# A change to a kernel

A Trainium2 kernel in raw Bass. Each change is traced through the code before it is run; then its result is given, and at the end why.

## The inputs

From the reference program:

~~~python
D_MODEL = 1024
BATCH = 1
SEQ = 256
DEPTH = 2
DEC_BATCH = 8
DEC_SEQ = 4
PAST_LEN = 1024
PAGE_SIZE = 128
N_EVEN = (DEPTH + 1) // 2
N_ODD = DEPTH // 2
H_A = 8
D_A = 64
Q_BLOCK = 128
MIX_A = H_A * D_A
H_B = 4
DK_B = 128
DV_B = 128
CONV_W = 4
DELTA_CHUNK = 64
CONV_DIM = H_B * (2 * DK_B + DV_B)
MIX_B = H_B * DV_B
MIX_EVEN = MIX_A + MIX_B
EVEN_WIDTHS = (MIX_A, MIX_A, MIX_A, H_A, CONV_DIM, H_B, H_B, MIX_B)
EVEN_PROJ = MIX_A * 3 + H_A + CONV_DIM + 2 * H_B + MIX_B
D_C = 2 * D_MODEL
H_C = 8
GD_C = D_C // H_C
CHUNK_C = 128
N_GROUPS = 4
EXPERTS_PER_GROUP = 8
N_EXPERTS = N_GROUPS * EXPERTS_PER_GROUP
TOP_K_INNER = 2
D_EXPERT = 256
EPS = 1e-6
kernel_name = 'fox_deltanet_gmlp_hmoe_step'
~~~

The reference program's inputs, by name, type and shape:

~~~text
x_prompt: float32 [1, 256, 1024]
x_sample: float32 [8, 4, 1024]
cache_k: float32 [1, 80, 128, 8, 64]
cache_v: float32 [1, 80, 128, 8, 64]
cache_logf: float32 [1, 80, 128, 8]
state_delta: float32 [1, 8, 4, 128, 128]
state_conv: float32 [1, 8, 3, 1536]
page_table: int32 [8, 8]
norm_mix: float32 [2, 1024]
norm_ffn: float32 [2, 1024]
norm_final: float32 [1024]
w_in_even: float32 [1, 1024, 3600]
w_out_even: float32 [1, 1024, 1024]
fox_forget_bias: float32 [1, 8]
dn_conv_w: float32 [1, 4, 1536]
dn_a_log: float32 [1, 4]
dn_dt_bias: float32 [1, 4]
dn_norm_w: float32 [1, 128]
w_in_odd: float32 [1, 1024, 4096]
gm_ln_w: float32 [1, 2048]
gm_ln_b: float32 [1, 2048]
gm_spatial_w: float32 [1, 8, 128, 128]
gm_spatial_b: float32 [1, 8, 128]
w_out_odd: float32 [1, 2048, 1024]
moe_router_group: float32 [2, 1024, 4]
moe_router_expert: float32 [2, 1024, 32]
moe_w_gate: float32 [2, 32, 1024, 256]
moe_w_up: float32 [2, 32, 1024, 256]
moe_w_down: float32 [2, 32, 256, 1024]
~~~

## The kernel

This version passes the check below. Parts that the changes do not touch are left out, as marked.

~~~python
from contextlib import ExitStack
import concourse.bass as bass
from concourse import mybir
F32 = mybir.dt.float32
I32 = mybir.dt.int32
ALU = mybir.AluOpType
ACT = mybir.ActivationFunctionType
AX = mybir.AxisListType
P = 128
D = 1024
KD = D // P
TP, NB, QS = 256, 8, 4
TS = NB * QS
T = TP + TS
# ... lines 15 to 19 left out
HB, DB = 4, 128
# ... lines 21 to 25 left out
NG, EG = 4, 8
NE = NG * EG
DE = 256
FT = DE // P
EC = 32
CS = 2 * EC
QE = P // EC
ECODE = 512
NOWHERE = 1.0e6
QC = D // 4
ROUNDS = (TP + TS) // EC
NQ = NE // QE
# ... lines 38 to 40 left out
MSLOTS, RSLOTS = 3 * QE, 18
UNIT = 2048
EVEN_UNITS, ODD_UNITS, MOE_UNITS = 18, 24, MSLOTS * NQ
X_TURN = 2
X_EXPERT = QE * X_TURN + QE - 1
SWAPPABLE = QE * X_TURN
DC = 2048
NU = DC // P
HC = 8
SEMS = """x_loaded small_loaded rest_loaded pagetab_loaded ss_done rms_done h_ready hT_ps hT_dve hT_act
 first_ps fz_copied   fz_ln
 proj_ps proj_done w_used kv_ps kv_copied    cs27 cst_done cw_done
  conv_raw conv_done
 pa_s_ps pa_max pa_exp pa_p pa_pt_ps pa_pt pa_o_ps pa_o
# ... lines 55 to 65 stand in the diff
def build(nc, t):
    ctx = ExitStack()
    with ctx:
        def sb(name, shape, dt=F32):
            return ctx.enter_context(nc.sbuf_tensor(name, shape, dt))
        s = Named({n: ctx.enter_context(nc.semaphore(n)) for n in SEMS})
        s_w = [ctx.enter_context(nc.semaphore(f"w_slot{i}")) for i in range(RSLOTS)]
        s_k = [ctx.enter_context(nc.semaphore(f"k_slot{i}")) for i in range(4)]
        s_v = [ctx.enter_context(nc.semaphore(f"v_quad{i}")) for i in range(2)]
        ps = ctx.enter_context(nc.psum_tensor("ps", [P, 8, 512], F32))
# ... lines 76 to 89 left out
        code = sb("code", [P, QE * EC])
        pcode = sb("pcode", [P, NQ])
        turn_of = sb("turn_of", [P, NQ])
        esr = sb("esr", [P, NE])
        osel = sb("osel", [P, EC + 1])
# ... lines 95 to 102 left out
        perm = sb("perm", [1, NE], I32)
# ... lines 104 to 111 left out
        ss, rms, rr, epsb = col(0, 15), col(15, 15), col(30, 15), col(45)
# ... lines 113 to 189 left out
        osr = wk(4096, T)
# ... lines 191 to 206 left out
        M = (RSLOTS - SLOTS) * UNIT
        rt = wk(M, 3, 320)
        pwT = wk(M + 1344, 2, T)
        spb = wk(M + 1920, 4, T)
        lgT = wk(M + 1920, T)
        av = wk(M + 3072, 2, DE)
        avT = wk(M + 3584, 2, FT, P)
        ysb = wk(M + 4096, D)
# ... lines 215 to 244 left out
        oh12, moved = (rt[:, :, o:o + 2 * NE].rearrange("p t (a e) -> p t a e", a=2) for o in (148, 84))
# ... lines 246 to 265 left out
            return ring[:, oslot(j), :].rearrange("p (c d) -> p c d", c=2)
        RL = MOE_UNITS // MSLOTS
        SEQ = [("unit", u) for u in range(MOE_UNITS)]
        in_slot = [[w for p, w in enumerate(SEQ) if p % RSLOTS == sl] for sl in range(RSLOTS)]
        def place(what):
            sl = SEQ.index(what) % RSLOTS
            return sl, in_slot[sl].index(what)
# ... lines 273 to 278 stand in the diff
            return MSLOTS * q + (QE + j if isinstance(r, int) and q in APART else 2 * j + 1)
        def slot_loads(sl, layer):
            own = len(in_slot[sl]) + ((ROUNDS - 1) * RL if sl < MSLOTS else 0)
            if sl >= SLOTS:
                return layer * own
            return len(range(sl, EVEN_UNITS, SLOTS)) + layer * (own + ODD_UNITS // SLOTS)
        def wait_even(eng, u):
            eng.wait_ge(s_w[u % SLOTS], 16 * (u // SLOTS + 1))
        def wait_odd(eng, j):
            eng.wait_ge(s_w[oslot(j)], 16 * (slot_loads(oslot(j), 1) - ODD_UNITS // SLOTS + j // SLOTS + 1))
        def wait_first(eng, layer, what):
            sl, i = place(what)
            eng.wait_ge(s_w[sl], 16 * (slot_loads(sl, layer) + i + 1))
        def wait_moe(eng, layer, r, u):
            if isinstance(r, int):
                wait_first(eng, layer, ("unit", u))
            else:
                sl = u % MSLOTS
                eng.wait_ge(s_w[sl], 16 * (slot_loads(sl, layer) + len(in_slot[sl]) - RL + u // MSLOTS + 1) + r * (16 * RL))
        def more(eng, layer):
            eng.wait_ge(s.flag_ready, layer + 1)
            return eng.value_load(flag[0:1, layer:layer + 1], min_val=0, max_val=1)
# ... lines 301 to 303 left out
        def skip_rounds(eng):
            for sm_, per in ((s.g_ps, KD * NQ), (s.gu_ps, NQ), (s.t_ps, NQ), (s.dn_ps, NQ), (s.o_ps, 5 * NQ),
                             (s.xga, 4 * NQ), (s.xgd, 4 * NQ), (s.at_ev, NQ), (s.silu, NQ), (s.act, NQ),
# ... lines 307 to 309 left out
            eng.wait_ge(s.p_chain, PC - 1)
            eng.sem_inc(s.p_chain, (ROUNDS - 1) * PC + 1)
# ... lines 312 to 359 left out
        def row_bank(k):
            return 5 + k % 3
        block = ctx.enter_context(nc.Block())
        @block.sync
        def _(sp):
# ... lines 365 to 378 left out
            def load(sl, src):
                sp.dma_start(ring[:, sl, :].rearrange("p (a b) -> p a b", a=src.shape[1]) if len(src.shape) == 3
                             else ring[:, sl, :], src).then_inc(s_w[sl], 16)
# ... lines 382 to 397 left out
            def place_of(u, r=0):
                q, j = u // MSLOTS, u % MSLOTS
                if j >= 2 * QE:
                    return QE * q + j - 2 * QE
                return QE * q + [w for w in range(QE) if u in (gate_no(r, q, w), up_no(r, q, w))][0]
            def moe_load(layer, r, u, which=None):
                j = u % MSLOTS
                e = place_of(u, r)
                gates = [gate_no(r, u // MSLOTS, w) for w in range(QE)]
# ... lines 407 to 417 stand in the diff
                    .then_inc(s.wu_half if hf else s_w[sl], 16)
            def first_free(layer, u):
# ... lines 420 to 426 stand in the diff
                    sp.wait_ge(s.dn_ps, past(layer, 0, NQ, q + 1))
                if place_of(old) == X_EXPERT:
                    sp.wait_ge(s.hot_ps, 4 * layer + (2 if j < 2 * QE else 3))
            def round_free(layer, r, u):
                q, j = u // MSLOTS, u % MSLOTS
                if j == 0:
                    sp.wait_ge(s.gu_ps, past(layer, r, NQ, q))
                if j == 2 * QE or u == 0:
                    sp.wait_ge(s.dn_ps, past(layer, r, NQ, q))
            def first_loads(layer):
                for u in range(RSLOTS, MOE_UNITS):
                    if u == MSLOTS * X_TURN:
                        sp.wait_ge(s.flag_ready, layer + 1)
                    which = None
                    if u >= MSLOTS * X_TURN:
                        which = sp.value_load(perm[0:1, place_of(u):place_of(u) + 1], min_val=0, max_val=NE - 1)
                    first_free(layer, u)
                    if u < MOE_UNITS - 2 * QE:
                        moe_load(layer, 0, u, which)
                    elif u < MOE_UNITS - QE:
                        up_half(layer, u, which, 0)
                    else:
                        if u == MOE_UNITS - QE:
# ... lines 450 to 458 stand in the diff
                sp.wait_ge(s.gu_ps, past(0, r, NQ, NQ))
                for j in (0, 1, 6, 7):
                    odd_load(j)
                sp.wait_ge(s.dn_ps, past(0, r, NQ, NQ))
                for j in range(2, 6):
                    odd_load(j)
            def final_weights(r):
                sp.wait_ge(s.gu_ps, past(1, r, NQ, NQ))
# ... lines 467 to 473 left out
            for l in range(2):
                rest.append((wr[:, l, :, 0:NG], t["moe_router_group"][l].rearrange("(p k) g -> p k g", k=KD)))
                rest.append((wr[:, l, :, NG:NG + NE], t["moe_router_expert"][l].rearrange("(p k) g -> p k g", k=KD)))
# ... lines 477 to 512 left out
            for layer in range(2):
# ... lines 514 to 535 left out
                with sp.Else():
                    for sl in range(MSLOTS):
                        wait_first(sp, layer, in_slot[sl][-1])
                        sp.sem_inc(s_w[sl], 16 * (ROUNDS - 1) * RL)
# ... lines 540 to 556 left out
        def _(pool):
# ... lines 558 to 613 left out
            for grp in range(2):
                with pool.Fori(0, 4) as bl:
                    for pg in range(NPAGE):
                        page = pool.value_load(ptab[0:1, bass.ds(bl * NPAGE + (grp * 32 + pg), 1)], min_val=0,
                                               max_val=cl.shape[0] - 1)
# ... lines 619 to 652 left out
        def _(pe):
# ... lines 654 to 739 left out
            for c in range(28):
# ... lines 741 to 758 left out
                if c >= 25:
                    if c == 25:
                        pe.wait_ge(s.dl_rms, 2)
# ... lines 762 to 1070 left out
            def o_prompt(h):
                b = ps[:, 6 + h % 2, :]
                if h >= 2:
                    pe.wait_ge(s.dl_o, h - 1)
# ... lines 1075 to 1077 left out
                mm(b[:, P:TP], Sp[:, 0, h, :], cv[:, h, P:TP], start=False, stop=False, skip_group_check=True)
            def o_sample(h):
                o, hs = ps[:, 6 + h % 2, TP:T], slice(TS * h, TS * (h + 1))
                mm(o, q4[hs, :], ident[hs, hs], start=False, stop=False, skip_group_check=True)
                mm(o, v4[hs, :], dq4[hs, :], start=False, stop=True, skip_group_check=True).then_inc(s.dl_o_ps, 1)
# ... lines 1083 to 1090 left out
            def broadcast(h):
                mm(ps[:, (5, 6, 7, 5)[h], 0:T], norm_row(h), osr[:, :], start=True,
                   stop=True).then_inc(s.dl_oss_ps, 1)
            def state_change(j):
                q, h = j // HB, j % HB
                if j >= 2:
                    pe.wait_ge(s.dl_su, j - 1)
                hs = slice(TS * h, TS * (h + 1))
                mm(ps[:, 6 + j % 2, :], k4[hs, :], vexp[hs, 4 * q:4 * q + 4, :], start=True,
                   stop=True).then_inc(s.dl_su_ps, 1)
            pe.wait_ge(s.dl_st_out, 1)
            out_proj(0, 0)
            pe.wait_ge(s.dl_osq, 1)
# ... lines 1104 to 1110 stand in the diff
            pe.wait_ge(s.dl_mixed, 3)
            broadcast(3)
            pe.wait_ge(s.dl_vexp, NB)
            state_change(0)
            state_change(1)
            pe.wait_ge(s.dl_mixed, HB)
            out_proj(2, 0)
# ... lines 1118 to 1124 left out
            def moe(layer, n):
# ... lines 1126 to 1155 left out
                def round_(r, part, ask=None):
                    def W(sm_, per, n):
                        pe.wait_ge(sm_, past(layer, r, per, n))
                    first = isinstance(r, int)
                    def gather(q, ks):
                        for k in ks:
# ... lines 1162 to 1175 left out
                            last.then_inc(s.g_ps, 1)
                    def gate_up(q, ks):
# ... lines 1178 to 1182 left out
                        for k in ks:
                            W((s.xgd, s.xga)[k % 2], 4 * NQ, 4 * q + k // 2 + 1)
                            for j in range(QE):
                                sl = moe_slot(r, MSLOTS * q + 2 * j)
# ... lines 1187 to 1189 left out
                        if KD - 1 in ks:
                            last.then_inc(s.gu_ps, 1)
                    def gate_part(q, ks, part):
                        if 0 in ks:
                            for j in range(QE):
                                wait_moe(pe, layer, r, (gate_no, up_no)[part](r, q, j))
                            if q >= 2 and part == 0:
                                W(s.act, NQ, q - 1)
                        elif q == NQ - 1 and part == 1:
                            pe.wait_ge(s.wu_half, 16 * QE * (layer + 1))
                        for k in ks:
                            if part == 0:
                                W((s.xgd, s.xga)[k % 2], 4 * NQ, 4 * q + k // 2 + 1)
                            for j in range(QE):
                                sl = moe_slot(r, (gate_no, up_no)[part](r, q, j))
# ... lines 1205 to 1207 left out
                        if KD - 1 in ks and part == 1:
                            last.then_inc(s.gu_ps, 1)
                        elif KD - 1 in ks and q == 0:
                            last.then_inc(s.part_ps, 1)
                    def spread():
                        pe.wait_ge(s.meta_rdy, 2 * layer + 2)
                        rows_taken(1)
                        for a, src in enumerate((sp1, sp2, w1, w2)):
                            for i in range(3):
                                last = tr(ps[:, (5, 6, 7, 2)[a], P * i:P * (i + 1)], bc(src[:, i, :], [P, P]), ident[:, :])
                            last.then_inc(s.spb_ps, 1)
                    def act_turn(q):
                        W(s.act, NQ, q + 1)
                        if q:
                            W(s.at_ev, NQ, q)
                        for f in range(FT):
                            last = tr(ps[:, 2, P * f:P * (f + 1)], av[:, q % 2, f::FT], ident[:, :])
                        last.then_inc(s.t_ps, 1)
                    def down(q):
                        for j in range(QE):
                            wait_moe(pe, layer, r, MSLOTS * q + 2 * QE + j)
                        W(s.at_ev, NQ, q + 1)
                        if q:
                            W(s.y_ev, 2 * NQ, 2 * q)
                        for f in range(FT):
                            for hf in range(2):
                                for j in range(QE):
                                    w = ring[:, moe_slot(r, MSLOTS * q + 2 * QE + j), :].rearrange("p (c d) -> p c d", c=2)
# ... lines 1236 to 1274 stand in the diff
                        if q == NQ - 3:
                            W(s.xgd, 4 * NQ, 4 * NQ)
                        elif q:
                            W(s.xadd, 5 * NQ, 5 * q)
                        for qr in range(4):
                            last = mm(ps[TS * qr:TS * (qr + 1), row_bank(0), 0:QC], pwT[:, q % 2, TP:T],
                                      ysb[:, QC * qr:QC * (qr + 1)], start=True, stop=True)
                        last.then_inc(s.o_ps, 1)
                        for j in range(1, 5):
                            i, hf = (j - 1) // 2, (j - 1) % 2
                            if q == NQ - 3 and j == 1:
                                W(s.xga, 4 * NQ, 4 * NQ)
                            if j >= 3:
                                W(s.xadd, 5 * NQ, 5 * q + j - 2)
                            mm(ps[:, row_bank(j), :], pwT[:, q % 2, P * i:P * (i + 1)], ysb[:, 512 * hf:512 * (hf + 1)],
                               start=True, stop=True).then_inc(s.o_ps, 1)
                    def rows_taken(q):
                        W(s.xgd, 4 * NQ, 4 * (q + 1))
                        W(s.xga, 4 * NQ, 4 * (q + 1))
                    def hot_in():
                        pe.wait_ge(s.hot_dve, 3 * layer + 1)
# ... lines 1296 to 1298 left out
                        last.then_inc(s.hot_ps, 1)
                    def hot_gate_up():
                        sl, n_ = place(("unit", MSLOTS * X_TURN + 2 * (X_EXPERT % QE)))[0], DE // QE
# ... lines 1302 to 1306 left out
                        last.then_inc(s.hot_ps, 1)
                    def hot_down():
                        pe.wait_ge(s.hot_dve, 3 * layer + 2)
# ... lines 1310 to 1315 left out
                        last.then_inc(s.hot_ps, 1)
                    def hot_out():
                        rows_taken(X_TURN + 3)
                        pe.wait_ge(s.hot_act, 3 * layer + 3)
# ... lines 1320 to 1325 left out
                        for j in range(QE):
                            js = slice(EC * j, EC * (j + 1))
                            last = mm(ps[js, 3, 0:QC], hot_pT[js, TP:T], hot_y[js, :], start=True, stop=True)
                        last.then_inc(s.hot_ps, 1)
                    def turn(q):
                        if q:
# ... lines 1332 to 1335 left out
                            if first and q == NQ - 1:
# ... lines 1337 to 1341 left out
                            if first and q == X_TURN:
                                hot_gate_up()
                                pe.wait_ge(s.hot_act, 3 * layer + 1)
                            if first and q == X_TURN + 1:
                                pe.wait_ge(s.hot_act, 3 * layer + 3)
                            if first and q == X_TURN + 3:
                                pe.wait_ge(s.hot_dve, 3 * layer + 3)
                            if q < NQ - 2:
                                out_rows(q - 1)
                            act_turn(q)
                            if q < NQ - 2:
                                gather(q + 1, range(KD))
                        else:
                            gather(1, range(3))
# ... lines 1356 to 1365 stand in the diff
                            spread()
                        if first and q == X_TURN - 1:
                            hot_in()
                        if first and q == X_TURN:
                            hot_down()
                        if first and q == X_TURN + 2:
                            hot_out()
                    if part == "turns":
                        for k in range(KD):
                            gather(0, (k,))
                            if k >= 2:
                                if first:
# ... lines 1378 to 1380 left out
                        if first:
# ... lines 1382 to 1389 left out
                    else:
                        for q in range(SPLIT, NQ):
                            turn(q)
                        if not first:
# ... lines 1394 to 1396 left out
                with pe.If(again[0] > 0):
                    round_(0, "end")
                    pe.wait_ge(s.xadd, past(layer, 0, 5 * NQ, 5 * NQ))
                    with pe.Fori(1, ROUNDS) as r:
                        round_(r, "turns")
                        round_(r, "end")
                        pe.wait_ge(s.xadd, past(layer, r, 5 * NQ, 5 * NQ))
# ... lines 1404 to 1406 left out
                with pe.Else():
                    round_(0, "end")
                    if layer == 0:
                        for j in range(3):
                            pe.wait_ge(s.xadd, added(0, j))
# ... lines 1412 to 1529 left out
        def _(act):
# ... lines 1531 to 1539 left out
            def hT_odd(n_, k):
                act.wait_ge(s.hT_ps, KD * n_ + k + 1)
                if n_ % 2:
                    A_(hT[:, k, :], ps[:, x_bank(k), 0:T], ACT.Copy).then_inc(s.hT_act, 1)
                else:
                    A_(hT[:, k, :], ps[:, k, 0:T], ACT.Copy, scale=nw[:, n_, k:k + 1]).then_inc(s.hT_act, 1)
            def scale_rows(n_, i):
                m = TOK[i][1]
                act.wait_ge(s.rr_done, rms_no(n_) + 1)
                A_(htok[0:m, i, :].rearrange("t (k p) -> t p k", k=KD), x[0:m, i, :].rearrange("t (p k) -> t p k", k=KD),
                   ACT.Copy, scale=rr[0:m, 3 * n_ + i:3 * n_ + i + 1]).then_inc(s.h_ready, 1)
# ... lines 1551 to 1554 left out
            def root(n_, j, i0, i1):
                act.wait_ge(s.ss_done, 3 * n_ + j)
                A_(rms[:, 3 * n_ + i0:3 * n_ + i1], ss[:, 3 * n_ + i0:3 * n_ + i1], ACT.Sqrt, scale=1.0 / D,
                   bias=epsb).then_inc(s.rms_done, 1)
# ... lines 1559 to 1576 left out
            def gates():
# ... lines 1578 to 1581 left out
                A_(fb, fa, ACT.Ln, bias=1.0).then_inc(s.fz_ln, 1)
# ... lines 1583 to 1588 left out
            for c in range(28):
                act.wait_ge(s.proj_ps, c + 1)
                b = ps[:, c % 4, :]
                if c < 12:
                    A_(xc[:, c, 3:XS], b[:, 0:TP], ACT.Copy)
                    A_(xc[:, c, XS:XC].rearrange("p (b w) -> p b w", b=NB)[:, :, 3:7],
                       b[:, TP:T].rearrange("p (b w) -> p b w", b=NB), ACT.Copy).then_inc(s.proj_done, 1)
# ... lines 1596 to 1600 left out
                else:
                    A_(vT[:, c - 24, :], b[:, 0:T], ACT.Copy).then_inc(s.proj_done, 1)
# ... lines 1603 to 1608 left out
                if c == 14:
# ... lines 1610 to 1613 left out
                    A_(cs27[:, :, 24:27], xc[:, :, TP:TP + 3], ACT.Copy).then_inc(s.cs27, 1)
# ... lines 1615 to 1617 left out
                if c == 24:
                    act.wait_ge(s.dl_ss_ps, 1)
                    A_(rec[:, :], ps[:, 4, 0:T], ACT.Sqrt, bias=epsb).then_inc(s.dl_rms, 1)
# ... lines 1621 to 1631 left out
            A_(vtok[:, 1, :], ps[:, 1, :], ACT.Copy).then_inc(s.kv_copied, 1)
            ch(A_(fz1[:, 0:1], epsb, ACT.Exp))
            for h in range(HA):
# ... lines 1635 to 1643 left out
                A_(pPT[:, h % 2, :], ps[:, 2 + h % 2, 0:384], ACT.Copy).then_inc(s.pa_pt, 1)
# ... lines 1645 to 1658 left out
            def k_tile(m):
# ... lines 1660 to 1664 left out
                A_(kpT[m // 4 % 2][:, m % 4].rearrange("p c (b a) -> p c a b", b=4),
                   ps[:, kt_bank(m), :].rearrange("p (c a b) -> p c a b", c=NPAIR, b=4), ACT.Copy).then_inc(s.kt_act, 1)
            for grp in range(2):
# ... lines 1668 to 1678 left out
                A_(sPT[0:TS, 8, :], ps[0:TS, 7, 0:P], ACT.Copy).then_inc(s.sa_pt, 1)
# ... lines 1680 to 1691 left out
            def rows_copied(j):
                i, m = j // 2, TOK[j // 2][1]
                act.wait_ge(s.dl_tok_ps, j + 1)
                A_((ktok if j % 2 == 0 else vtok)[0:m, i, :], ps[0:m, row_bank_of(j), :], ACT.Copy).then_inc(s.dl_tok, 1)
# ... lines 1696 to 1707 left out
            for i in range(3):
                m = TOK[i][1]
                for h in range(HB):
                    A_(kbe[0:m, i, h, :], kdt[0:m, i, h, :], ACT.Copy, scale=bex[0:m, i, h:h + 1])
                    A_(vb[0:m, i, h, :], vb[0:m, i, h, :], ACT.Copy, scale=beta[0:m, i, h:h + 1])
            act.wait_ge(s.dl_cols, 2)
            for i in range(3):
                m = TOK[i][1]
                for h in range(HB):
                    last = A_(kdt[:, i, h, :] if i < 2 else k4[TS * h:TS * (h + 1), :], kdt[0:m, i, h, :], ACT.Copy,
                              scale=kdc[0:m, i, h:h + 1])
            last.then_inc(s.dl_scaled, 1)
            for i in range(3):
                act.wait_ge(s.dl_w_ps, i + 1)
                src = ps[:, 2 * i + 1, :].rearrange("p (h c) -> p h c", h=HB)
                if i < 2:
                    A_(wkT[:, i], src, ACT.Copy).then_inc(s.dl_w, 1)
                else:
                    act.wait_ge(s.pool_chain, consts_made + 3)
                    A_(wqd[:, :, 0, :, 0:QS], src[:, :, 0:TS].rearrange("p h (b q) -> p h b q", q=QS), ACT.Copy).then_inc(s.dl_w, 1)
            act.wait_ge(s.dl_s_ps, 2)
            A_(q4, ps[:, 4, 0:P], ACT.Copy).then_inc(s.dl_w, 1)
            for h in range(HB):
                act.wait_ge(s.dl_o_ps, h + 1)
                A_(oT[:, h, :], ps[:, 6 + h % 2, 0:T], ACT.Copy).then_inc(s.dl_o, 1)
# ... lines 1733 to 1739 stand in the diff
            act.dma_start(t["delta_sample"][0].rearrange("b h k v -> k (b h) v"), S0[:, :, :]).then_inc(s.out_misc, 16)
            def moe(layer, n_):
                norm_stats(n_)
                act.wait_ge(s.rl_ps, 2 * layer + 1)
                A_(lgT[0:36, :], ps[0:36, 4, 0:T], ACT.Copy).then_inc(s.rl_sb, 1)
                scale_rows(n_, 2)
                act.wait_ge(s.rt_e4x, 3 * layer + 1)
# ... lines 1747 to 1751 left out
                def round_(r, part, ask=None):
                    first = isinstance(r, int)
                    def W(sm_, per, n):
                        act.wait_ge(sm_, past(layer, r, per, n))
                    def rows_in(q):
                        for k in range(1, KD, 2):
                            W(s.g_ps, KD * NQ, KD * q + k + 1)
                            w = P + EC if first and q == X_TURN else P
                            A_(xgT[q % 2][:, k, 0:w], ps[:, row_bank(k), 0:w], ACT.Copy, scale=nw[:, n_, k:k + 1])\
                                .then_inc(s.xga, 1)
                    def turn(q):
                        if q == NQ - 2:
                            rows_in(q + 1)
                        W(s.gu_ps, NQ, q + 1)
                        if q >= 2:
                            W(s.act, NQ, q - 1)
                        A_(sg[:, q % 2], ps[:, q % 2, 0:DE], ACT.Silu).then_inc(s.silu, 1)
                        if first and q == X_TURN:
                            act.wait_ge(s.hot_ps, 4 * layer + 2)
                            A_(hot_sg, ps[:, (X_TURN + 1) % 2, 0:DE // QE], ACT.Silu).then_inc(s.hot_act, 1)
                        W(s.t_ps, NQ, q + 1)
                        A_(avT[:, q % 2], ps[:, 2, 0:FT * P].rearrange("p (f c) -> p f c", f=FT), ACT.Copy)\
                            .then_inc(s.at_ev, 1)
# ... lines 1775 to 1788 stand in the diff
                        if first and q == X_TURN:
                            act.wait_ge(s.hot_ps, 4 * layer + 3)
                            A_(hot_y, ps[:, 7, 0:QC], ACT.Copy).then_inc(s.hot_act, 1)
                    if part == "turns":
                        rows_in(0)
                        for q in range(SPLIT):
                            turn(q)
# ... lines 1796 to 1800 left out
                def opening(ready):
                    A_(fz1[:, 0:1], epsb, ACT.Sqrt)
# ... lines 1803 to 1820 left out
                with act.Else():
                    round_(0, "end")
                    opening(lambda j: act.wait_ge(s.xadd, added(layer, j)))
# ... lines 1824 to 1829 left out
            def gelu(ev, dst, sums):
                if ev in ("s0", "s1"):
                    for qr in range(4):
                        un = 4 * (ev == "s1") + qr
                        acc_ = {"accum_out": lsum[0:TS, 16 + un:17 + un]} if sums else {}
                        last = A_(dst[0:TS, 2, QC * un:QC * (un + 1)], ps[TS * qr:TS * (qr + 1), 4, 0:QC], ACT.Gelu,
                                  scale=rr[0:TS, 8:9], **acc_)
                else:
                    n, i = ev
                    acc_ = {"accum_out": lsum[:, 8 * i + n:8 * i + n + 1]} if sums else {}
                    last = A_(dst[:, i, 512 * n:512 * (n + 1)], ps[:, (2 * n + i) % 4, :], ACT.Gelu,
                              scale=rr[:, 6 + i:7 + i], **acc_)
# ... lines 1842 to 1845 left out
            for ev in U_ORDER:
# ... lines 1847 to 1855 left out
                if e == 3:
                    act.wait_ge(s.gm_sq, 3)
                    A_(lrs, lss, ACT.Sqrt, scale=1.0 / DC, bias=epsb).then_inc(s.gm_sq, 1)
            act.wait_ge(s.gm_sum, 6)
            act.dma_start(t["chunk_v"][0].rearrange("b l c -> (b l) c"), vrow[0:TS, 2, :]).then_inc(s.out_misc, 16)
            for c in range(NU):
                h, e = c // 2, c % 2
                act.wait_ge(s.gm_t_ps, c + 1)
                A_(uT[:, c, :], ps[:, 7 if e == 0 else 5 + h % 2, 0:T], ACT.Copy).then_inc(s.gm_t, 1)
# ... lines 1865 to 1867 left out
        def _(dve):
# ... lines 1869 to 1874 left out
            def inverse(n_, j, i0, i1):
                dve.wait_ge(s.rms_done, rms_no(n_) + j)
                V.reciprocal(rr[:, 3 * n_ + i0:3 * n_ + i1], rms[:, 3 * n_ + i0:3 * n_ + i1]).then_inc(s.rr_done, 1)
# ... lines 1878 to 1896 left out
            V.memset(wsm[:, :, 16:EC], 0.0).then_inc(s.fz_copied, 1)
# ... lines 1898 to 1970 left out
            dve.wait_ge(s.dl_rms, 1)
            V.reciprocal(rec[:, :], rec[:, :]).then_inc(s.dl_rms, 1)
# ... lines 1973 to 1997 left out
            for h in range(HA + 2):
# ... lines 1999 to 2013 left out
                if h >= 2:
                    g, o = h - 2, 64 * (h % 2)
                    dve.wait_ge(s.pa_o_ps, h - 1)
                    V.tensor_copy(mixT[o:o + 64, g // 2, 0:TP], ps[o:o + 64, 4 + g % 2, 0:TP]).then_inc(s.pa_o, 1)
# ... lines 2018 to 2142 left out
            for i in range(2):
                dve.wait_ge(s.dl_u_ps, inv_no(6, i))
                scaled_half(i, slice(64, 128), slice(0, 64), inv_ps(i, 0)[:, :, 0:64]).then_inc(s.dl_u, 1)
# ... lines 2146 to 2153 left out
            V.tensor_tensor(wqd[:, :, 1, :, 0:QS], cv[:, 0:HB, TP:T].rearrange("p h (b q) -> p h b q", q=QS),
# ... lines 2155 to 2171 left out
            V.tensor_tensor(Sp[:, 1], Sp[:, 1], hv(2), ALU.add).then_inc(s.dl_st_out, 1)
            dve.wait_ge(s.dl_s, 2)
            for b in range(NB):
                V.tensor_scalar(vexp[:, b, :], v4, bsel[:, b:b + 1], None, ALU.mult).then_inc(s.dl_vexp, 1)
            S04 = S0.rearrange("p (b h) e -> p b h e", h=HB)
            for h in range(HB):
                last = V.tensor_tensor(S04[:, :, h, :], S04[:, :, h, :],
                                       bc(eR[:, 2, h, QS - 1:TS:QS].rearrange("p (b o) -> p b o", o=1), [P, NB, P]),
                                       ALU.mult)
# ... lines 2181 to 2189 stand in the diff
            for j in range(8):
                q, h = j // HB, j % HB
                dve.wait_ge(s.dl_su_ps, j + 1)
                V.tensor_tensor(S04[:, 4 * q:4 * q + 4, h, :], S04[:, 4 * q:4 * q + 4, h, :],
                                ps[:, 6 + j % 2, :].rearrange("p (b e) -> p b e", b=4), ALU.add).then_inc(s.dl_su, 1)
            def add_out(n):
                dve.wait_ge(s.gm_o_ps, 5 * n + 1)
                for qr in range(4):
                    xs = x[0:TS, 2, QC * qr:QC * (qr + 1)]
                    last = V.tensor_tensor(xs, xs, ps[TS * qr:TS * (qr + 1), 4, 0:QC], ALU.add)
                last.then_inc(s.x_new, 1)
                for b in range(4):
                    dve.wait_ge(s.gm_o_ps, 5 * n + b + 2)
                    xs = x[:, b // 2, 512 * (b % 2):512 * (b % 2 + 1)]
                    last = V.tensor_tensor(xs, xs, ps[:, b, :], ALU.add)
# ... lines 2205 to 2207 left out
            def first_of(dst, eq, width, base):
                rv = bc(rev[:, NE - width:NE].rearrange("p (o c) -> p o c", o=1), [P, 3, width])
# ... lines 2210 to 2212 left out
            def moe(layer, n_):
# ... lines 2214 to 2263 left out
                def swap():
# ... lines 2265 to 2283 left out
                    V.tensor_copy(perm[:, :], swap_x[0:1, :]).then_inc(s.flag_ready, 1)
# ... lines 2285 to 2293 left out
                def round_(r, part, ask=None):
                    def W(sm_, per, n):
                        dve.wait_ge(sm_, past(layer, r, per, n))
                    def places(q):
# ... lines 2298 to 2301 left out
                        last.then_inc(s.p_chain, 1)
# ... lines 2303 to 2306 left out
                        last.then_inc(s.p_rdy, 1)
                    def places_back(q):
                        if q >= 2:
                            W(s.o_ps, 5 * NQ, 5 * (q - 1))
                        V.scalar_tensor_tensor(pwT[:, q % 2, :], spb[:, 0, :], pcode[:, q:q + 1], spb[:, 2, :],
                                               ALU.is_equal, ALU.mult)
                        V.scalar_tensor_tensor(pw2, spb[:, 1, :], pcode[:, q:q + 1], spb[:, 3, :],
                                               ALU.is_equal, ALU.mult).then_inc(s.p_chain, 1)
                        W(s.p_chain, PC, 2 * q + (3 if q + 1 < NQ else 2))
                        V.tensor_tensor(pwT[:, q % 2, :], pwT[:, q % 2, :], pw2, ALU.add).then_inc(s.pw_rdy, 1)
                    def rows_in(q):
                        for k in range(0, KD, 2):
                            W(s.g_ps, KD * NQ, KD * q + k + 1)
                            w = P + EC if first and q == X_TURN else P
                            V.tensor_scalar(xgT[q % 2][:, k, 0:w], ps[:, row_bank(k), 0:w], nw[:, n_, k:k + 1], None,
                                            ALU.mult)\
                                .then_inc(s.xgd, 1)
                    def rows_out(q):
                        W(s.o_ps, 5 * NQ, 5 * q + 1)
                        for qr in range(4):
                            xs = x[0:TS, 2, QC * qr:QC * (qr + 1)]
                            last = V.tensor_tensor(xs, xs, ps[TS * qr:TS * (qr + 1), row_bank(0), 0:QC], ALU.add)
                        last.then_inc(s.xadd, 1)
                        for j in range(1, 5):
                            i, hf = (j - 1) // 2, (j - 1) % 2
# ... lines 2332 to 2349 stand in the diff
                            V.tensor_scalar(hot_x[0:m, i, :], hot_code[0:m], sp1[0:m, i, :], None, ALU.is_equal)
                            last = V.tensor_scalar(hot_w[0:m, i, :], hot_code[0:m], sp1[0:m, i, :], w1[0:m, i, :],
                                                   ALU.is_equal, ALU.mult)
                        ch(last)
                        for i, (r0, m) in enumerate(TOK):
                            last = V.scalar_tensor_tensor(pl[0:m, i, P:P + EC], hot_code[0:m], sp2[0:m, i, :],
                                                          hot_x[0:m, i, :], ALU.is_equal, ALU.add)
# ... lines 2357 to 2361 left out
                        for i, (r0, m) in enumerate(TOK):
                            a, b = (bc(z[0:m, i:i + 1, :], [m, QE, EC]) for z in (hot_w, hot_x))
                            last = V.tensor_tensor(hot_pw[0:m, i, :].rearrange("p (j c) -> p j c", j=QE), a, b, ALU.add)
                        last.then_inc(s.hot_dve, 1)
                    def hot_out():
                        dve.wait_ge(s.hot_ps, 4 * layer + 4)
                        for j in range(QE):
                            xs = x[:, 0:2, QC * j:QC * (j + 1)]
                            V.tensor_tensor(xs, xs, ps[:, HOT_BANK[j], :].rearrange("p (i c) -> p i c", i=2), ALU.add)
                        for j in range(QE):
                            xs = x[0:TS, 2, QC * j:QC * (j + 1)]
                            last = V.tensor_tensor(xs, xs, ps[EC * j:EC * (j + 1), 3, 0:QC], ALU.add)
                        last.then_inc(s.hot_dve, 1)
                    first = isinstance(r, int)
                    def turn(q):
# ... lines 2377 to 2381 left out
                        if first and q == 0:
# ... lines 2383 to 2387 left out
                        W(s.silu, NQ, q + 1)
# ... lines 2389 to 2392 left out
                        if first and q == X_TURN:
                            dve.wait_ge(s.hot_act, 3 * layer + 2)
                            n_ = DE // QE
                            ch(V.tensor_tensor(hot_av, ps[:, (X_TURN + 1) % 2, n_:2 * n_].rearrange("p (c f) -> p f c", f=FT),
                                               hot_sg.rearrange("p (c f) -> p f c", f=FT), ALU.mult))
                            V.transpose(hot_avT.rearrange("p f c -> p (f c)"), hot_av.rearrange("p f c -> p (f c)"))\
                                .then_inc(s.hot_dve, 1)
                        if q < NQ - 2:
                            rows_in(q + 1)
# ... lines 2402 to 2419 stand in the diff
                        if first and q == X_TURN + 2:
                            hot_out()
                    if part == "turns":
                        places(0)
                        if first:
                            weights()
                            counts()
# ... lines 2427 to 2432 left out
                    else:
                        for q in range(SPLIT, NQ):
                            turn(q)
                        if not first:
                            rows_out(NQ - 1)
                def next_slots(r):
                    for a in (spq1, spq2, spb[:, 0:2, :]):
                        last = V.tensor_scalar(a, a, float(-EC), None, ALU.add)
                    last.then_inc(s.p_chain, 1)
                    dve.wait_ge(s.p_chain, past(layer, r, PC, PC))
# ... lines 2443 to 2538 left out
~~~

## The check

Each version is built for the chip and then run in the instruction-level simulator with its race detector on. The run must end, and the outputs must be finite and agree with the reference within bounds. A version can fail by a data race, a semaphore race, a deadlock, NaN or inf, wrong values, a read of memory that it has not written, or a refusal by the build. The simulator fills memory that was never written with NaN and refuses most reads of bytes that still belong to an earlier tile.

## Change 1, to the kernel above

~~~diff
--- before.py
+++ after.py
@@ -55,11 +55,11 @@
  kpage_free vpage_free kt_ps kt_act kt_dve ks_done bias_pages sa_s_ps sa_max sa_exp sa_pt_ps sa_pt sa_o_ps sa_o
  s0_loaded dl_sq dl_ss_ps dl_rms dl_qk dl_tok_ps dl_tok dl_R_ps dl_eR dl_cols_ps dl_cols dl_dt dl_dtx dl_kk_ps dl_kk
  dl_mt dl_u_ps dl_u dl_t_ps dl_t dl_scaled dl_w_ps dl_w dl_qdec   dl_s_ps dl_s
- dl_o_ps dl_o dl_osq dl_oss_ps dl_orms dl_mixed dl_vexp dl_su_ps dl_su dl_st_out
+ dl_o_ps dl_o dl_osq dl_oss_ps dl_mixed dl_vexp dl_su_ps dl_su dl_st_out
   x_new ws_loaded ws_ps ws_done   gm_v_ps gm_v gm_u_ps gm_u gm_sum gm_sq
  gm_m_ps gm_m gm_t_ps gm_t gm_o_ps rl_ps rl_sb rt_e4x rt_exp2 rank_ps flag_ready meta_rdy
- p_rdy p_chain pw_rdy spb_ps spb_act spb_dve g_ps xgd xga gu_ps silu act t_ps at_ev dn_ps y_ev o_ps xadd
- hot_ps hot_act hot_dve wd_half wu_half part_ps
+ p_rdy p_chain pw_rdy spb_ps spb_ev g_ps xgd xga gu_ps silu act t_ps at_ev dn_ps y_ev y_quarter o_ps xadd
+ hot_ps hot_act hot_dve wd_half wd_last wu_half part_ps
  rr_done  out_misc dve_chain act_chain pool_chain """.split()
 class Named(dict):
     __getattr__ = dict.__getitem__
@@ -273,6 +273,7 @@
         def moe_slot(r, u):
             return place(("unit", u))[0] if isinstance(r, int) else u % MSLOTS
         APART = (0, NQ - 1)
+        DOWN_COLS = (slice(0, 512), slice(512, 768), slice(768, 1024))
         def gate_no(r, q, j):
             return MSLOTS * q + (j if isinstance(r, int) and q in APART else 2 * j)
         def up_no(r, q, j):
@@ -407,11 +408,11 @@
                 m = WD if j >= 2 * QE else WG if u in gates else WU
                 w = m[layer, e:e + 1] if which is None else m[layer, bass.ds(which, 1)]
                 load(moe_slot(r, u), w.rearrange("e (p k) f -> p (e k f)", p=P))
-            def down_half(layer, u, which, hf):
-                sl, cs = moe_slot(0, u), slice(512 * hf, 512 * (hf + 1))
+            def down_cols(layer, u, which, part):
+                sl, cs = moe_slot(0, u), DOWN_COLS[part]
                 sp.dma_start(ring[:, sl, :].rearrange("p (c d) -> p c d", c=FT)[:, :, cs],
                              WD[layer, bass.ds(which, 1)].rearrange("e (p c) d -> p (e c) d", p=P)[:, :, cs])\
-                    .then_inc(s.wd_half if hf else s_w[sl], 16)
+                    .then_inc((s_w[sl], s.wd_half, s.wd_last)[part], 16)
             def up_half(layer, u, which, hf):
                 sl, cs = moe_slot(0, u), slice(UNIT // 2 * hf, UNIT // 2 * (hf + 1))
                 sp.dma_start(ring[:, sl, cs], WU[layer, bass.ds(which, 1)].rearrange("e (p k) f -> p (e k f)", p=P)[:, cs])\
@@ -420,7 +421,7 @@
                 old = u - RSLOTS
                 q, j = old // MSLOTS, old % MSLOTS
                 if old in [gate_no(0, 0, w) for w in range(QE)]:
-                    sp.wait_ge(s.part_ps, 2 * layer + 1)
+                    sp.wait_ge(s.part_ps, 3 * layer + 1)
                 elif j < 2 * QE:
                     sp.wait_ge(s.gu_ps, past(layer, 0, NQ, q + 1))
                 else:
@@ -450,9 +451,11 @@
                             for v in range(MOE_UNITS - 2 * QE, MOE_UNITS - QE):
                                 up_half(layer, v, sp.value_load(perm[0:1, place_of(v):place_of(v) + 1], min_val=0,
                                                                 max_val=NE - 1), 1)
-                        down_half(layer, u, which, 0)
-                for u in range(MOE_UNITS - QE, MOE_UNITS):
-                    down_half(layer, u, sp.value_load(perm[0:1, place_of(u):place_of(u) + 1], min_val=0, max_val=NE - 1), 1)
+                        down_cols(layer, u, which, 0)
+                for part in (1, 2):
+                    for u in range(MOE_UNITS - QE, MOE_UNITS):
+                        down_cols(layer, u, sp.value_load(perm[0:1, place_of(u):place_of(u) + 1], min_val=0, max_val=NE - 1),
+                                  part)
             def odd_load(j):
                 load(oslot(j), odd_src[j])
             def odd_first(r):
@@ -1104,7 +1107,7 @@
             norm_sums(6, osq, HB, s.dl_oss_ps)
             out_proj(0, 1)
             out_proj(1, 0)
-            pe.wait_ge(s.dl_orms, 2)
+            pe.wait_ge(s.dl_rms, 4)
             for h in range(3):
                 broadcast(h)
             out_proj(1, 1)
@@ -1236,39 +1239,41 @@
                                     last = mm(ps[EC * j:EC * (j + 1), 3 + hf, :], avT[:, q % 2, f, EC * j:EC * (j + 1)],
                                               w[:, f, 512 * hf:512 * (hf + 1)], start=f == 0, stop=f == FT - 1)
                         last.then_inc(s.dn_ps, 1)
-                    def down_half(hf):
+                    def down_last(part):
                         q = NQ - 1
-                        if hf:
-                            pe.wait_ge(s.wd_half, 16 * QE * (layer + 1))
+                        if part:
+                            pe.wait_ge((s.wd_half, s.wd_last)[part - 1], 16 * QE * (layer + 1))
                         else:
                             for j in range(QE):
                                 wait_moe(pe, layer, r, MSLOTS * q + 2 * QE + j)
                             W(s.at_ev, NQ, q + 1)
                             W(s.y_ev, 2 * NQ, 2 * q)
+                        cs = DOWN_COLS[part]
                         for f in range(FT):
                             for j in range(QE):
                                 w = ring[:, moe_slot(r, MSLOTS * q + 2 * QE + j), :].rearrange("p (c d) -> p c d", c=2)
-                                last = mm(ps[EC * j:EC * (j + 1), 3 + hf, :], avT[:, q % 2, f, EC * j:EC * (j + 1)],
-                                          w[:, f, 512 * hf:512 * (hf + 1)], start=f == 0, stop=f == FT - 1)
-                        last.then_inc(s.dn_ps if hf else s.part_ps, 1)
-                    def rows_half(hf):
-                        q = NQ - 1
-                        W(s.y_ev, 2 * NQ, 2 * q + 1 + hf)
-                        if hf == 0:
+                                last = mm(ps[EC * j:EC * (j + 1), (3, 4, 2)[part], 0:cs.stop - cs.start],
+                                          avT[:, q % 2, f, EC * j:EC * (j + 1)], w[:, f, cs], start=f == 0, stop=f == FT - 1)
+                        last.then_inc(s.dn_ps if part == 2 else s.part_ps, 1)
+                    def rows_last(part):
+                        q, cs = NQ - 1, DOWN_COLS[part]
+                        if part == 1:
+                            pe.wait_ge(s.y_quarter, layer + 1)
+                        else:
+                            W(s.y_ev, 2 * NQ, 2 * q + 1 + part // 2)
+                        if part == 0:
                             W(s.pw_rdy, NQ, q + 1)
                             W(s.xadd, 5 * NQ, 5 * q)
-                        else:
-                            W(s.xadd, 5 * NQ, 5 * q + 1)
-                        for qr in range(2 * hf, 2 * hf + 2):
-                            last = mm(ps[TS * qr:TS * (qr + 1), row_bank(0), 0:QC], pwT[:, q % 2, TP:T],
-                                      ysb[:, QC * qr:QC * (qr + 1)], start=True, stop=True)
-                        if hf:
-                            last.then_inc(s.o_ps, 1)
+                        for qr in range(cs.start // QC, cs.stop // QC):
+                            mm(ps[TS * qr:TS * (qr + 1), row_bank(0), 0:QC], pwT[:, q % 2, TP:T],
+                               ysb[:, QC * qr:QC * (qr + 1)], start=True, stop=True)
                         for i in range(2):
-                            if hf and i:
-                                W(s.xadd, 5 * NQ, 5 * q + 2)
-                            mm(ps[:, row_bank(1 + i), :], pwT[:, q % 2, P * i:P * (i + 1)], ysb[:, 512 * hf:512 * (hf + 1)],
-                               start=True, stop=True).then_inc(s.o_ps, 1)
+                            if part == 2:
+                                W(s.xadd, 5 * NQ, 5 * q + 1 + i)
+                            last = mm(ps[:, i if part == 1 else row_bank(1 + i), 0:cs.stop - cs.start],
+                                      pwT[:, q % 2, P * i:P * (i + 1)], ysb[:, cs], start=True, stop=True)
+                            if part != 1 or i:
+                                last.then_inc(s.o_ps, 1)
                     def out_rows(q):
                         W(s.y_ev, 2 * NQ, 2 * q + 2)
                         W(s.pw_rdy, NQ, q + 1)
@@ -1356,10 +1361,12 @@
                             act_turn(0)
                             gather(1, range(3, KD))
                         if first and q == NQ - 1:
-                            down_half(0)
-                            rows_half(0)
-                            down_half(1)
-                            rows_half(1)
+                            down_last(0)
+                            down_last(1)
+                            rows_last(0)
+                            rows_last(1)
+                            down_last(2)
+                            rows_last(2)
                         else:
                             down(q)
                         if first and q == 0:
@@ -1733,7 +1740,7 @@
             act.wait_ge(s.dl_o, HB)
             A_(osq[:, :, :], oT[:, :, :], ACT.Square).then_inc(s.dl_osq, 1)
             act.wait_ge(s.dl_oss_ps, 1)
-            A_(osr[:, :], ps[:, 6, 0:T], ACT.Sqrt, scale=1.0 / DB, bias=epsb).then_inc(s.dl_orms, 1)
+            A_(osr[:, :], ps[:, 6, 0:T], ACT.Sqrt, scale=1.0 / DB, bias=epsb).then_inc(s.dl_rms, 1)
             act.wait_ge(s.dl_st_out, 1)
             act.dma_start(t["delta_prompt"][0, 0].rearrange("h k v -> k h v"), Sp[:, 1]).then_inc(s.out_misc, 16)
             act.wait_ge(s.dl_su, 8)
@@ -1775,14 +1782,17 @@
                         if q < NQ - 2:
                             rows_in(q + 1)
                         if first and q == NQ - 1:
-                            act.wait_ge(s.part_ps, 2 * layer + 2)
+                            act.wait_ge(s.part_ps, 3 * layer + 2)
                         else:
                             W(s.dn_ps, NQ, q + 1)
                         A_(ysb[:, 0:512], ps[:, 3, :], ACT.Copy).then_inc(s.y_ev, 1)
+                        if first and q == NQ - 1:
+                            W(s.dn_ps, NQ, q + 1)
+                            A_(ysb[:, 768:1024], ps[:, 2, 0:QC], ACT.Copy).then_inc(s.y_ev, 1)
                         if first and q == 0:
                             for a in (0, 2):
                                 act.wait_ge(s.spb_ps, 4 * layer + a + 1)
-                                A_(spb[:, a, :], ps[:, (5, 6, 7, 2)[a], 0:T], ACT.Copy).then_inc(s.spb_act, 1)
+                                A_(spb[:, a, :], ps[:, (5, 6, 7, 2)[a], 0:T], ACT.Copy).then_inc(s.spb_ev, 1)
                         if first and q == X_TURN - 1:
                             act.wait_ge(s.hot_ps, 4 * layer + 1)
                             A_(hot_pT, ps[:, 7, 0:T], ACT.Copy).then_inc(s.hot_act, 1)
@@ -2181,9 +2191,9 @@
             ch(last)
             dve.wait_ge(s.dl_o, HB)
             V.scalar_tensor_tensor(gT, oT, onw, gT, ALU.mult, ALU.mult)
-            dve.wait_ge(s.dl_orms, 1)
-            V.reciprocal(osr[:, :], osr[:, :]).then_inc(s.dl_orms, 1)
-            dve.wait_ge(s.dl_orms, 2)
+            dve.wait_ge(s.dl_rms, 3)
+            V.reciprocal(osr[:, :], osr[:, :]).then_inc(s.dl_rms, 1)
+            dve.wait_ge(s.dl_rms, 4)
             for h in range(HB):
                 dve.wait_ge(s.dl_oss_ps, 2 + h)
                 V.tensor_tensor(mixT[:, 4 + h, :], gT[:, h, :], ps[:, (5, 6, 7, 5)[h], 0:T], ALU.mult).then_inc(s.dl_mixed, 1)
@@ -2332,18 +2342,21 @@
                             xs = x[:, i, 512 * hf:512 * (hf + 1)]
                             W(s.o_ps, 5 * NQ, 5 * q + j + 1)
                             V.tensor_tensor(xs, xs, ps[:, row_bank(j), :], ALU.add).then_inc(s.xadd, 1)
-                    def rows_half(hf):
-                        q = NQ - 1
-                        W(s.o_ps, 5 * NQ, 5 * q + 1 + 2 * hf)
-                        for qr in range(2 * hf, 2 * hf + 2):
+                    def rows_last(part):
+                        q, cs = NQ - 1, DOWN_COLS[part]
+                        W(s.o_ps, 5 * NQ, 5 * q + (1, 3, 4)[part])
+                        for qr in range(cs.start // QC, cs.stop // QC):
                             xs = x[0:TS, 2, QC * qr:QC * (qr + 1)]
                             last = V.tensor_tensor(xs, xs, ps[TS * qr:TS * (qr + 1), row_bank(0), 0:QC], ALU.add)
-                        if hf:
+                        if part == 2:
                             last.then_inc(s.xadd, 1)
                         for i in range(2):
-                            xs = x[:, i, 512 * hf:512 * (hf + 1)]
-                            W(s.o_ps, 5 * NQ, 5 * q + 1 + i + 3 * hf)
-                            V.tensor_tensor(xs, xs, ps[:, row_bank(1 + i), :], ALU.add).then_inc(s.xadd, 1)
+                            if i and part != 1:
+                                W(s.o_ps, 5 * NQ, 5 * q + (2, 3, 5)[part])
+                            last = V.tensor_tensor(x[:, i, cs], x[:, i, cs],
+                                                   ps[:, i if part == 1 else row_bank(1 + i), 0:cs.stop - cs.start], ALU.add)
+                            if part != 1:
+                                last.then_inc(s.xadd, 1)
                     def hot_places():
                         ch(V.tensor_scalar(hot_code, code[:, 0:EC], hcd, None, ALU.add))
                         for i, (r0, m) in enumerate(TOK):
@@ -2402,18 +2415,19 @@
                         if q == NQ - 3:
                             places(NQ - 1)
                         if first and q == NQ - 1:
-                            rows_half(0)
-                        W(s.dn_ps, NQ, q + 1)
-                        V.tensor_copy(ysb[:, 512:1024], ps[:, 4, :]).then_inc(s.y_ev, 1)
-                        if first and q == NQ - 1:
-                            rows_half(1)
+                            dve.wait_ge(s.part_ps, 3 * layer + 3)
+                            V.tensor_copy(ysb[:, 512:768], ps[:, 4, 0:QC]).then_inc(s.y_quarter, 1)
+                            for part in range(3):
+                                rows_last(part)
+                        else:
+                            W(s.dn_ps, NQ, q + 1)
+                            V.tensor_copy(ysb[:, 512:1024], ps[:, 4, :]).then_inc(s.y_ev, 1)
                         if q == 0:
                             if first:
                                 for a in (1, 3):
                                     dve.wait_ge(s.spb_ps, 4 * layer + a + 1)
-                                    V.tensor_copy(spb[:, a, :], ps[:, (5, 6, 7, 2)[a], 0:T]).then_inc(s.spb_dve, 1)
-                                dve.wait_ge(s.spb_act, 2 * layer + 2)
-                                dve.wait_ge(s.spb_dve, 2 * layer + 2)
+                                    V.tensor_copy(spb[:, a, :], ps[:, (5, 6, 7, 2)[a], 0:T]).then_inc(s.spb_ev, 1)
+                                dve.wait_ge(s.spb_ev, 4 * layer + 4)
                             places_back(0)
                             if first:
                                 hot_places()
~~~

### Trace

1. Hunks in order.
 - SEMS: `dl_orms`, `spb_act`, `spb_dve` go; `spb_ev`, `y_quarter`, `wd_last` come.
 - `DOWN_COLS`: column slices 0:512, 512:768, 768:1024.
 - SP: `down_half` becomes `down_cols`, three DMAs per unit on `s_w[sl]`, `wd_half`, `wd_last`; `part_ps` wait 2·layer+1 becomes 3·layer+1; the load tail loops over parts 1 and 2.
 - PE: wait `dl_rms` 4 before `broadcast`; `down_last` (banks 3, 4, 2); `rows_last` (banks 5, 6, 7 and 0, 1); new call order.
 - ACT: Sqrt into `osr` increments `dl_rms`; `part_ps` 3·layer+2; a second last-turn copy `ysb[:, 768:1024]` from bank 2; `spb_ev`.
 - DVE: reciprocal of `osr` on `dl_rms` 3 and 4; `rows_last`; a 256-column `ysb` copy with `y_quarter`; `spb_ev` wait 4·layer+4.

2. Semaphore budget: three names out, three in, so the number created by `Named({n: ...})` is unchanged. No printed line still uses a removed name.

3. Can the merged `dl_rms` be met by the wrong increment? ACT at c=24 gives 1; DVE waits 1 and gives 2; PE waits 2 at c=25. The third increment is the ACT Sqrt behind `dl_oss_ps` 1, which comes from PE work later in its queue than c=25. DVE waits 3, gives 4, then waits 4 before reading; PE waits 4. Each value has one producer, and each step follows the last, so this chain is unambiguous.

4. `spb_ev`: in layer 0, ACT adds two (a = 0, 2) and DVE two (a = 1, 3), and the only printed wait is for 4. The order of the two engines is irrelevant because all four are needed. Could layer 1 increments arrive early? They need `spb_ps` 5 or more, from `spread()` behind `meta_rdy` 4, which the layer 1 routing must supply after DVE has passed its layer 0 wait. Closed.

5. `part_ps` per layer: the q=0 gate part gives 1, `down_last(0)` gives 2, `down_last(1)` gives 3; part 2 increments `dn_ps` instead. Waits are SP 1, ACT 2, DVE 3, then 4, 5, 6 in layer 1. `gate_part` on q=7 does not increment it, because of `q == 0`. `dn_ps` still gets one per turn.

6. Weight loads. Part 0 puts 16 on `s_w[sl]` for each unit as before, so `slot_loads` holds. Parts 1 and 2 each cover QE=4 units: 64 on `wd_half` and 64 on `wd_last`, against waits of 16·4·(layer+1), 64 then 128. Each wait is for the full sum, so mixed partial completions cannot release it. Three slices cover columns 0 to 1024 without overlap. Ring reuse by `odd_first` waits on all of `dn_ps`, after part 2.

7. `y_ev` in turn q=7 (2q=14): PE first waits 14. ACT gives 15 after `part_ps` 2 and 16 after `dn_ps`. DVE no longer adds to it in this turn, and PE waits 15 in part 0 and 16 in part 2. Part 1 waits `y_quarter` layer+1, from the DVE copy of bank 4. The per-round total stays 2·NQ = 16.

8. `o_ps`, with 5q=35: part 0 gives 36 and 37, part 1 only at i=1 gives 38, part 2 gives 39 and 40. DVE waits 36, 37; then 38 once; then 39, 40. At 38 both part 1 products and quarter 2 are earlier in the PE queue; the Trainium skill's tensor-engine page states that matmuls complete in program order. `xadd`: part 0 gives 36, 37; part 1 none; part 2 gives sample rows 38, then 39, 40. The order and total are those of the old halves, so tile-completion thresholds remain consistent.

9. Is there a cycle? PE runs down 0, down 1, rows 0 (ACT 15), rows 1 (`y_quarter`), down 2 (`wd_last`), rows 2 (ACT 16). DVE waits `part_ps` 3, copies, then waits `o_ps` 36. The copy needs no row result. ACT's second copy needs `dn_ps`, which follows rows 1. `pw_rdy` for q=7 was already needed before the DVE wait at this place, so its producer precedes the insertion. No cycle appears.

10. Bank 2 for part 2: it last held the turn 7 transposes. `down_last(0)` waits `at_ev` q+1, the ACT copy out of bank 2, so the later overwrite is ordered. ACT reads columns 0:256 after `dn_ps`, and PE's part 2 rows wait for that copy.

11. Banks 0 and 1 for part 1: the turn 7 gate and up values sit in bank 1, turn 6 in bank 0. The `act` product follows silu, `act_turn` waits `act`, and PE later waits `at_ev` 8. Readers are finished. DVE's reads of these banks come before its part 2 `xadd` increments, and a following round waits for all `xadd`; layer 0's Else waits the three `added` values. The layer 1 continuation is left out.

12. Banks 3 and 4: down 0 waits `y_ev` 14, covering both earlier readers. Down 1 writes only bank 4 columns 0:256, exactly what DVE copies. `ysb` receives 0:512, 512:768 and 768:1024, each after the prior turn's PE reads, since the releasing increments come from later PE work.

13. Banks 6 and 7: part 2 waits `xadd` 36 before bank 6 and 37 before bank 7, DVE's part 0 reads. Closed.

14. Bank 5: the old second half waited `xadd` 5q+1 before its sample matmuls; now part 1 writes quarter 2 with no wait on DVE's part 0 reads. Can they collide? TS=32, so part 0 is read on partitions 0–63, part 1 writes 64–95, part 2 writes 96–127. Bytes are disjoint. The Trainium skill's PSUM page says different 32-partition quadrants of one bank were measured clean, and `first_mm` clears only written quadrants. Part 2 against the read of quarter 2 is the same case. Under that rule there is no conflict; a checker working by whole bank would object.

15. Operands: widths agree at 512 or 256 everywhere, DVE takes one PSUM input, and ACT reads `ps[:, 2, 0:QC]` into 256 columns. Same-engine reuse of `x` from turn 6 is ordered through `xadd` 35, PE, and `o_ps`.

16. Every renamed count balances, and no cycle or unordered byte was found. The riskiest new access is the quarter 2 write into bank 5 beside DVE's reads of quarters 0 and 1; the partition slice `TS * qr:TS * (qr + 1)` puts it in another quadrant. A pass is forecast, with a bank conflict as the remaining risk.

Verdict before the run: it passes the check (chance of passing: 77 in 100).

### Result

The version passed the check. It also gave the right result on a Trainium2 chip.

## Why change 1 passed

A near version failed with a semaphore race:

~~~text
SemaphoreRace: DVE (I-16637) increments semaphore 216:y_ev from 15 to 16 and is not ordered after PE (I-10183)'s wait for it >= 15, which can be met by Activation (I-14237) (incremented it to 15) and also by this update: on hardware the wait may pass after either.
~~~

From that version to this one:

~~~diff
--- before.py
+++ after.py
@@ -59,5 +59,5 @@
   x_new ws_loaded ws_ps ws_done   gm_v_ps gm_v gm_u_ps gm_u gm_sum gm_sq
  gm_m_ps gm_m gm_t_ps gm_t gm_o_ps rl_ps rl_sb rt_e4x rt_exp2 rank_ps flag_ready meta_rdy
- p_rdy p_chain pw_rdy spb_ps spb_ev g_ps xgd xga gu_ps silu act t_ps at_ev dn_ps y_ev y_last o_ps xadd
+ p_rdy p_chain pw_rdy spb_ps spb_ev g_ps xgd xga gu_ps silu act t_ps at_ev dn_ps y_ev y_quarter o_ps xadd
  hot_ps hot_act hot_dve wd_half wd_last wu_half part_ps
  rr_done  out_misc dve_chain act_chain pool_chain """.split()
@@ -1258,8 +1258,8 @@
                     def rows_last(part):
                         q, cs = NQ - 1, DOWN_COLS[part]
-                        if part == 2:
-                            pe.wait_ge(s.y_last, layer + 1)
+                        if part == 1:
+                            pe.wait_ge(s.y_quarter, layer + 1)
                         else:
-                            W(s.y_ev, 2 * NQ, 2 * q + 1 + part)
+                            W(s.y_ev, 2 * NQ, 2 * q + 1 + part // 2)
                         if part == 0:
                             W(s.pw_rdy, NQ, q + 1)
@@ -1789,5 +1789,5 @@
                         if first and q == NQ - 1:
                             W(s.dn_ps, NQ, q + 1)
-                            A_(ysb[:, 768:1024], ps[:, 2, 0:QC], ACT.Copy).then_inc(s.y_last, 1)
+                            A_(ysb[:, 768:1024], ps[:, 2, 0:QC], ACT.Copy).then_inc(s.y_ev, 1)
                         if first and q == 0:
                             for a in (0, 2):
@@ -2417,5 +2417,5 @@
                         if first and q == NQ - 1:
                             dve.wait_ge(s.part_ps, 3 * layer + 3)
-                            V.tensor_copy(ysb[:, 512:768], ps[:, 4, 0:QC]).then_inc(s.y_ev, 1)
+                            V.tensor_copy(ysb[:, 512:768], ps[:, 4, 0:QC]).then_inc(s.y_quarter, 1)
                             for part in range(3):
                                 rows_last(part)
~~~

The easiest place to break is the last turn's `y_ev` count, with q=7. PE enters `rows_last(0)` by waiting for 15, and that must mean ACT has written `ysb[:, 0:512]`.

In the near version DVE ended its copy of `ysb[:, 512:768]` with `.then_inc(s.y_ev, 1)`. That copy waits only for `part_ps` 3·layer+3 and ACT's copy for 3·layer+2; neither waits for the other. Either engine could therefore bring `y_ev` to 15. This is what the message reports: PE's wait for 15 can be met by Activation or by DVE. On a chip PE could then multiply columns ACT had not written; that harm was not run.

Here DVE increments `y_quarter`, and PE waits for it at part 1. Both `y_ev` increments of this turn come from ACT. The one to 16 also follows `dn_ps`, which PE posts in `down_last(2)`, after its wait for 15. Before the change DVE's last increment likewise waited for `dn_ps`, posted after `rows_half(0)`.

The deciding rule lies behind the message: a wait must not be satisfiable by an increment that it does not count and that is ordered neither after the wait nor after the increments it counts.

The trace in hindsight. The forecast was right. Step 7 decided it: ACT gives 15 and 16, and DVE "no longer adds to it in this turn". It did not ask whether another engine could meet the wait for 15, the question the near version fails.

One sentence of step 6 is false: "Ring reuse by `odd_first` waits on all of `dn_ps`". Loads 0, 1, 6 and 7 wait for `gu_ps`; only loads 2 to 5 wait for `dn_ps`.

Step 4's layer 1 routing rested on left-out lines; step 9's place of the `pw_rdy` producer followed from the printed waits of the version before, which passes. The pass settles step 14's doubt about whole-bank objections for this checker. The right chip result is one observation beside the skill page's quadrant measurements.

To carry over. When a last turn is split so that two engines finish pieces independently, check each wait on a shared counter for whether the other engine's increment could meet it first. Where it could, give that piece its own semaphore or order its increment after the wait or after the increments that the wait counts.
